# A change to a kernel

A Trainium2 kernel in Tile for eight cores. Each change is traced through the code before it is run; then its result is given, and at the end why.

## The inputs

From the reference program:

~~~python
D_MODEL = 2048
BATCH = 1
SEQ = 256
DEPTH = 1
HEAD_DIM = D_MODEL // 16
FOX_HEADS = 6
SWA_HEADS = 6
SWA_KV_HEADS = 2
MEM_HEADS = 4
MEM_LEN = 256
WINDOW = 128
Q_BLOCK = 128
D_FF = 5632
EPS = 1e-6
NEG_INF = -1e30
FOX_W = FOX_HEADS * HEAD_DIM
SWA_Q_W = SWA_HEADS * HEAD_DIM
SWA_KV_W = SWA_KV_HEADS * HEAD_DIM
MEM_W = MEM_HEADS * HEAD_DIM
MIX_WIDTH = FOX_W + SWA_Q_W + MEM_W
IN_SPLITS = [FOX_W, FOX_W, FOX_W, FOX_HEADS, SWA_Q_W, SWA_KV_W, SWA_KV_W, MEM_W]
IN_WIDTH = int(sum(IN_SPLITS))
IN_CUTS = [int(c) for c in np.cumsum(IN_SPLITS)[:-1]]
kernel_name = "hybrid_fox_swa_memory_macaron"
_drawn_inputs = setup_float32
def setup_float32(seed: int = 0) -> dict:
    key = jax.random.key(0)
    ks = jax.random.split(key, 32)
    f32 = jnp.float32
    def w(k, shape, fan_in):
        return jax.random.normal(k, shape, f32) * (fan_in ** -0.5)
    def gain(k, shape):
        return 1.0 + 0.02 * jax.random.normal(k, shape, f32)
    L = DEPTH
    return {
        "x": jax.random.normal(ks[0], (BATCH, SEQ, D_MODEL), f32),
        "mem": jax.random.normal(ks[1], (BATCH, MEM_LEN, D_MODEL), f32),
        "ffn1_norm": gain(ks[2], (L, D_MODEL)),
        "ffn1_gate": w(ks[3], (L, D_MODEL, D_FF), D_MODEL),
        "ffn1_up": w(ks[4], (L, D_MODEL, D_FF), D_MODEL),
        "ffn1_down": w(ks[5], (L, D_FF, D_MODEL), D_FF),
        "mix_norm": gain(ks[6], (L, D_MODEL)),
        "mem_norm": gain(ks[7], (L, D_MODEL)),
        "w_in": w(ks[8], (L, D_MODEL, IN_WIDTH), D_MODEL),
        "forget_bias": jax.random.uniform(ks[9], (L, FOX_HEADS), f32, 1.0, 4.0),
        "w_mem_k": w(ks[10], (L, D_MODEL, MEM_W), D_MODEL),
        "w_mem_v": w(ks[11], (L, D_MODEL, MEM_W), D_MODEL),
        "fox_q_gain": gain(ks[12], (L, HEAD_DIM)),
        "fox_k_gain": gain(ks[13], (L, HEAD_DIM)),
        "swa_q_gain": gain(ks[14], (L, HEAD_DIM)),
        "swa_k_gain": gain(ks[15], (L, HEAD_DIM)),
        "swa_sinks": jax.random.normal(ks[16], (L, SWA_HEADS), f32),
        "mem_q_gain": gain(ks[17], (L, HEAD_DIM)),
        "mem_k_gain": gain(ks[18], (L, HEAD_DIM)),
        "w_out": w(ks[19], (L, MIX_WIDTH, D_MODEL), MIX_WIDTH),
        "ffn2_norm": gain(ks[20], (L, D_MODEL)),
        "ffn2_gate": w(ks[21], (L, D_MODEL, D_FF), D_MODEL),
        "ffn2_up": w(ks[22], (L, D_MODEL, D_FF), D_MODEL),
        "ffn2_down": w(ks[23], (L, D_FF, D_MODEL), D_FF),
    }
def setup_float32(seed=0):
    import zlib
    import numpy as np
    out = dict(_drawn_inputs(seed))
    spreads = {}
    factors = {'ffn1_norm': 6.214,
     'mix_norm': 6.513,
     'mem_norm': 8.0,
     'fox_q_gain': 8.0,
     'fox_k_gain': 8.0,
     'swa_q_gain': 8.0,
     'swa_k_gain': 8.0,
     'swa_sinks': 103.597,
     'mem_q_gain': 8.0,
     'mem_k_gain': 8.0,
     'ffn2_norm': 7.552}
    for name, (base, spread) in spreads.items():
        noise = np.random.default_rng([zlib.crc32(name.encode()), seed]).standard_normal(out[name].shape)
        drawn = base * np.exp(spread * noise) if base else spread * noise
        out[name] = __import__('jax').numpy.asarray(drawn.astype(out[name].dtype))
    for name, factor in factors.items():
        out[name] = (out[name] * factor).astype(out[name].dtype)
    return out
def setup_inputs():
    return {k: jnp.asarray(v).astype(jnp.bfloat16) for k, v in setup_float32(0).items()}
~~~

## The kernel

This version passes the check below. Parts that the changes do not touch are left out, as marked.

~~~python
import numpy as np
import ml_dtypes
from contextlib import ExitStack
from concourse import bass, mybir
AF = mybir.ActivationFunctionType
ALU = mybir.AluOpType
AX = mybir.AxisListType
f16 = mybir.dt.float16
bf16 = mybir.dt.bfloat16
f32 = mybir.dt.float32
G8 = [list(range(8))]
EPS = 1e-6
NEG = -1e30
AXES = ("core_a", "core_b", "hbm")
FC = 704
HS = 16.0
AHEAD = 760 * 1024
LNEXP = "natural_log_exp_and_others"
SILU = "silu_and_others"
# ... lines 20 to 26 stand in the diff
        "w_mem_v": (None, None, ("core_b", "hbm")),
        "mem": (None, AXES, None),
        "mix_norm": (None, AXES),
        "ffn2_norm": (None, AXES),
    }
COL0 = (0, 256, 768, 1024, 1536, 1792, 512, 1280)
COL1 = (3078, 3334, 2310, 2822, 3846, 2048, 3590, 2566)
TYPE0 = ("fq", "fq", "fk", "fk", "v", "v", "fq", "fk")
TYPE1 = ("sk", "v", "sq", "sq", "mq", "v", "mq", "sq")
# ... lines 36 to 43 left out
TYPES = ("fq", "fk", "sq", "sk", "mq", "mk")
def core_table():
    slopes = (2.0 ** (-8.0 * np.arange(1, 7) / 6)).astype(np.float32)
    t = np.zeros((8, 128, 48), np.float32)
    for c in range(8):
        r = t[c]
        for b, ty in enumerate((TYPE0[c], TYPE1[c])):
# ... lines 51 to 58 left out
        if h0 is None:
# ... lines 60 to 62 left out
            for R in range(8):
# ... lines 64 to 76 left out
        for R in range(8):
# ... lines 78 to 86 left out
def kernel(tc, ins, outs):
    nc = tc.nc
    out = outs[0]
    V, S, T, SY, PO = nc.vector, nc.scalar, nc.tensor, nc.sync, nc.gpsimd
# ... lines 91 to 96 left out
    d_mask = nc.inline_tensor(np.concatenate([causal, sprev, full], 1).astype(ml_dtypes.bfloat16), name="c_mask")
    jj_ = np.arange(256)
    negu = np.stack([np.where((tb * 128 + p)[:, None] <= jj_[None, :], -1.0, 0.0) for tb in range(2)], 1)
    d_negu = nc.inline_tensor(negu.astype(np.float16), name="c_negu")
# ... lines 101 to 103 left out
    with ExitStack() as es:
        sb = es.enter_context(tc.sbuf_pool(name="sb", bufs=1))
# ... lines 106 to 108 left out
        def bank(tag, shape, dt=f32, name=None):
            return pp.tile(shape, dt, tag=tag, name=name or tag)
        def t_(name, shape, dt=f32, tag=None):
            return sb.tile(shape, dt, tag=tag or name, name=name)
        loads = []
        def load(o, i, **kw):
            ld = SY.dma_start(out=o, in_=i, **kw)
            ahead = 0
            for prev, size in reversed(loads):
                ahead += size
                if ahead >= AHEAD + size:
                    tc.add_manual_dep(ld.ins, prev.ins.name, mybir.DependencyInfo(mybir.DependencyClass.Sync, mybir.DependencyReason.DATA), reason="load pacing")
                    break
            loads.append((ld, 2 * int(np.prod(o.shape))))
            return ld
        queue = []
        def pump(n, after):
            for i in range(n):
                if queue:
                    ld = queue.pop(0)()
                    if i == 0:
                        tc.add_manual_dep(ld.ins, after.ins.name, mybir.DependencyInfo(mybir.DependencyClass.Sync, mybir.DependencyReason.DATA), reason="loads behind the exchange")
        def rng(eng, e, lo, hi):
            return eng.snap(e).with_bounds(min_val=lo, max_val=hi) if not isinstance(e, int) else e
        def rstd_(o, i, n, bias=None):
            S.activation(o, i, AF.Ln, scale=1.0 / n, bias=bias if bias is not None else 0.0)
            S.activation(o, o, AF.Exp, scale=-0.5)
# ... lines 136 to 138 left out
        xs = [t_(f"xs{tb}", [128, 2048], bf16) for tb in range(2)]
        SY.dma_start(out=xs[0][:, 0:512], in_=xv[:, 0, 0:512])
        grow1 = t_("grow1", [16, 128], bf16)
        S.dma_start(out=grow1[:], in_=ins["ffn1_norm"][0].rearrange("(k p) -> k p", p=128))
        identb = t_("identb", [128, 128], bf16)
        S.dma_start(out=identb[:], in_=d_identb[:, :])
        pidp = PO.partition_id()
        pidv = V.partition_id()
        tab = t_("tab", [128, 48])
        PO.dma_start(out=tab[:], in_=d_tab[bass.ds(pidp, 1), :, :].rearrange("c p n -> (c p) n"))
        ident32 = t_("ident32", [128, 128])
        PO.dma_start(out=ident32[:], in_=d_ident32[:, :])
        grow = t_("grow", [10, 128], bf16)
        PO.dma_start(out=grow[0:2], in_=ins["mix_norm"][0].rearrange("(k p) -> k p", p=128))
        PO.dma_start(out=grow[2:4], in_=ins["ffn2_norm"][0].rearrange("(k p) -> k p", p=128))
        for n, nm in enumerate(("fox_q_gain", "fox_k_gain", "swa_q_gain", "swa_k_gain", "mem_q_gain", "mem_k_gain")):
            PO.dma_start(out=grow[4 + n:5 + n], in_=ins[nm][0:1, :])
        gmemb = t_("gmemb", [128, 4, 4], bf16)
        PO.dma_start(out=gmemb[:], in_=ins["mem_norm"][0].rearrange("(q p j) -> p q j", q=4, j=4))
        pos = t_("pos", [128, 2])
        PO.dma_start(out=pos[:], in_=d_pos[:, :])
        fbs = t_("fbs", [128, 12], bf16)
        PO.dma_start(out=fbs[:, 0:6], in_=ins["forget_bias"][0:1, :].to_broadcast([128, 6]))
        PO.dma_start(out=fbs[:, 6:12], in_=ins["swa_sinks"][0:1, :].to_broadcast([128, 6]))
        wgu, mix = {}, {}
        def load_x(tb, c0, c1):
            load(xs[tb][:, c0:c1], xv[:, tb, c0:c1])
        def gu_tiles(ffn, ci, ks):
            w = t_(f"wgu{ffn}_{ci}", [128, 4, 2 * FC], bf16, tag=f"wgu{ci}")
            mx = t_(f"wmx{ffn}_{ci}", [128, 4, 2, 64], bf16, tag=f"wmx{ci}")
            for n, k in enumerate(ks):
                wgu[ffn, k] = (w, n, mx)
            mix[ffn, ci] = (mx, w[:].rearrange("p k (a f) -> p k a f", a=2))
            return w
        def load_gu(ffn, ci, ks, hs=(0, 2)):
            w = wgu[ffn, ks[0]][0]
            for h in hs:
                for part, nm in enumerate(("gate", "up")):
                    src = ins[f"ffn{ffn}_{nm}"][0].rearrange("(k p) f -> p k f", p=128)
                    k0 = ks[h]
                    sl = src[:, k0:k0 + 2, :] if ks[1] - ks[0] == 1 else src[:, k0:k0 + 3:2, :]
                    load(w[:, h:h + 2, part * FC:(part + 1) * FC], sl)
        def mix_copy(ffn, ci, h):
            mx, wv_ = mix[ffn, ci]
            V.tensor_copy(mx[:, h:h + 2], wv_[:, h:h + 2, :, 640:704])
        CH1 = [[4 * c + i for i in range(4)] for c in range(4)]
        CH2 = [[0, 2, 4, 6], [8, 10, 12, 14], [1, 3, 5, 7], [9, 11, 13, 15]]
        for c in range(4):
            gu_tiles(1, c, CH1[c])
        ms = t_("ms", [128, 512], bf16)
# ... lines 189 to 193 left out
        load_x(1, 512, 1024)
        load_gu(1, 1, CH1[1], (0,))
        load_x(0, 1024, 2048)
        load_gu(1, 1, CH1[1], (2,))
        load_x(1, 1024, 2048)
        load_gu(1, 2, CH1[2], (0,))
        for q in range(4):
# ... lines 201 to 237 stand in the diff
        for c in range(4):
            gu_tiles(2, c, CH2[c])
        def late_loads():
            for c in range(4):
                ks = CH2[c]
                w = wgu[2, ks[0]][0]
                for h in (0, 2):
# ... lines 245 to 264 stand in the diff
        V.memset(onesh[:], 1.0)
        ones32 = t_("ones32", [128, 128])
        V.memset(ones32[:], 1.0)
        epst = t_("epst", [128, 1])
        V.memset(epst[:], EPS)
        mhalf = t_("mhalf", [128, 1])
        V.memset(mhalf[:], -0.5)
        sendq = [t_(f"sendq{h}", [128, 10, 128], f16) for h in range(2)]
        for h in range(2):
            PO.memset(sendq[h][:], 0.0)
        pw = bank("t0", [128, 128], f32, "pw")
# ... lines 276 to 284 stand in the diff
        PO.tensor_tensor(t18[:, 12:18], tab[:, 30:36], fbs[:, 6:12], op=ALU.mult)
        lfb = [t_(f"lfb{h}", [128, 2, 128], f16) for h in range(2)]
        lfs = t_("lfs", [128, 2, 128], f16)
        def split16(dst, col, nm, E=PO):
            lo = t_(nm, [128, 1])
            E.tensor_scalar(dst[:, 0, :], ones32[:], col, None, op0=ALU.mult)
            E.tensor_tensor(lo[:], col, dst[:, 0, 0:1], op=ALU.subtract)
# ... lines 292 to 294 left out
        PO.memset(selc[:], 0.0)
        for r0 in (0, 64):
            PO.tensor_scalar(selc[r0:r0 + 48], onesb[0:48], tab[0:48, 46:47], None, op0=ALU.mult)
        ccol = t_("ccol", [48, 2, 2])
        PO.tensor_scalar(ccol[:, :, 0], tab[0:48, 16:18], 1.0 / 2048, None, op0=ALU.mult)
        PO.tensor_scalar(ccol[:, :, 1], tab[0:48, 16:18], EPS / 8, None, op0=ALU.mult)
        stgb = t_("stgb", [112, 2, 128], bf16)
        PO.memset(stgb[:], 0.0)
        for b in range(2):
            PO.tensor_scalar(isq[:, b, :], onesb[:], tab[:, 14 + b:15 + b], None, op0=ALU.mult)
        split16(lfs, tab[:, 40:41], "lfsw")
        S.preload_act_table_set(LNEXP)
        pg1 = bank("t1", [128, 16], bf16, "pg1")
        T.transpose(pg1[:], grow1[:], identb[0:16, 0:16])
        g1 = t_("g1", [128, 16])
        V.tensor_copy(g1[:], pg1[:])
        xg1 = [t_(f"xg1_{h}", [128, 16, 128], f16) for h in range(2)]
        ssqx = t_("ssqx", [128, 2, 2])
        def x_part(h, c):
            parts = ((0, 2, 0), (2, 4, 1)) if h == 0 and c == 0 else ((0, 4, 0),)
            for n, (a, b, act) in enumerate(parts):
                pt = bank(f"t{(n + c) % 2}", [128, b - a, 128], bf16, f"pt{h}{c}{a}")
                for i in range(a, b):
                    k = 4 * c + i
                    T.transpose(pt[:, i - a, :], xs[h][:, k * 128:(k + 1) * 128], identb[:])
# ... lines 320 to 330 left out
        def gu_banks(ffn):
            return [[bank(f"b{3 * h + i}", [128, 4, 128], f32, f"gu{ffn}_{h}_{i}") for i in range(3)] for h in range(2)]
        class GateUp:
# ... lines 334 to 340 left out
            def go(self, ks, ups=(0, 1)):
                for up in ups:
                    for k in ks:
                        for n in range(up, 10, 2):
                            self.mm(n, k)
                        self.fresh = False
                if 1 in ups:
                    for k in ks:
                        self.mm(10, k)
            def finish(self, ks, order, rbc, hl):
                pend = None
                for b in order:
                    for n in range(4 * b, min(4 * b + 4, 11)):
                        for k in ks:
                            self.mm(n, k, k == ks[-1])
                    G = self.banks[b]
                    u = tp.tile([128, 2, 128], f16, tag="u16", name="u16")
                    t1 = tp.tile([128, 2, 128], f32, tag="t1", name="t1")
                    t2 = tp.tile([128, 2, 128], f16, tag="t2", name="t2")
                    S.activation(u[:], G[:, 1:4:2, :] if b < 2 else G[:, 1:3, :], AF.Copy, scale=1.0 / HS)
                    V.tensor_tensor(t1[:], G[:, 0:3:2, :], rbc.unsqueeze(1).to_broadcast([128, 2, 128]), op=ALU.mult)
                    if pend is not None:
                        yield pend[0], pend[1]()
                    if b < 2:
                        S.activation(t2[:], t1[:], AF.Silu)
                    else:
                        S.activation(t2[:, 0, :], t1[:, 0, :], AF.Silu)
                        S.activation(t2[64:128, 1, :], t1[0:64, 1, :], AF.Silu)
                    def mult(b=b, u=u, t2=t2):
                        if b < 2:
                            return V.tensor_tensor(hl[:, 2 * b:2 * b + 2, :], u[:], t2[:], op=ALU.mult)
                        V.tensor_tensor(hl[:, 4, :], u[:, 0, :], t2[:, 0, :], op=ALU.mult)
                        return V.tensor_tensor(hl[0:64, 5, :], u[64:128, 1, :], t2[64:128, 1, :], op=ALU.mult)
                    pend = (b, mult)
                yield pend[0], pend[1]()
        gu1 = [GateUp(1, b, lambda k, h=h: xg1[h][:, k, :]) for h, b in enumerate(gu_banks(1))]
        hl1 = [t_(f"hl1_{h}", [128, 6, 128], f16, tag=f"hl{h}") for h in range(2)]
# ... lines 378 to 384 left out
        def bcast(cc, sem, o, i, then=0, **kw):
            inc = cc.remote_dma_broadcast_einops(o, i, remote_sem=cc.sems[sem], **kw)
            if then:
                pump(then, PO.memset(tick[:], 0.0))
            cc.wait_inc(cc.sems[sem], inc, acquire=[o])
        x_part(0, 0)
        mix_copy(1, 0, 0)
        gu1[0].go([0, 1], (0,))
        x_part(1, 0)
        gu1[0].go([0, 1], (1,))
# ... lines 395 to 410 left out
        pg = bank("t0", [128, 10], bf16, "pg")
        T.transpose(pg[:], grow[:], identb[0:10, 0:10])
# ... lines 413 to 415 left out
        ssm = t_("ssm", [128, 1])
        jkm = t_("jkm", [128, 512], bf16, tag="mn")
        S.activation(jkm[:], ms[:], AF.Square, accum_out=ssm[:])
        r32 = t_("r32", [128, 32], tag="warm")
        V.tensor_reduce(r32[:], ident32[:].rearrange("p (q r) -> p r q", q=4), axis=AX.X, op=ALU.add)
        same = t_("same", [128, 4, 32], tag="stgn")
        V.tensor_copy(same[:], r32[:].unsqueeze(1).to_broadcast([128, 4, 32]))
# ... lines 423 to 432 stand in the diff
        rstd_(rcm[:], pq[:], 2048, epst[:])
        mn = t_("mn", [128, 512], f16)
        V.tensor_scalar(mn[:], ms[:], rcm[:], None, op0=ALU.mult)
        pair(0, 5)
        pb = bank("t0", [128, 256], f32, "pb")
        T.matmul(pb[:], onesh[:], dg[:].rearrange("p a b -> p (a b)"), start=True, stop=True)
        rbc1 = t_("rbc1", [128, 256])
        V.tensor_copy(rbc1[:], pb[:])
# ... lines 441 to 464 stand in the diff
        V.tensor_reduce(sel[:], t18[:].rearrange("p (a b) -> p a b", a=3), axis=AX.X, op=ALU.add)
        sink = t_("sink", [128, 2, 2])
        for s in range(2):
            PO.tensor_scalar(sink[:, :, s], pos[:], tab[:, 41 + s:42 + s], sel[:, 1 + s:2 + s], op0=ALU.mult, op1=ALU.add)
            PO.tensor_scalar(sink[:, :, s], sink[:, :, s], tab[:, 43 + s:44 + s], None, op0=ALU.add)
# ... lines 470 to 522 stand in the diff
                T.matmul(pst[:, 0, :], onesb[:, 0:6], sq[:, d, :], start=(d == 0), stop=False, skip_group_check=True)
            for d in range(2):
# ... lines 525 to 533 stand in the diff
            def __init__(self, h, tags, ftag):
                self.h = h
                self.pj = [bank(tags[b], [128, 2, 128], f32, f"pj{h}_{b}") for b in range(2)]
                self.pF = bank(ftag, [128, 4, 128], f32, f"pF{h}")
                self.sq = t_(f"sqp{h}", [128, 4, 128], bf16, tag="sqp")
                for b in range(2):
                    w = t_(f"stgn{h}{b}", [48, 128], tag="stgn")
                    V.tensor_scalar(w[:], stg[h][:, 0, :], ccol[:, b, 0:1], ccol[:, b, 1:2], op0=ALU.mult, op1=ALU.add)
                    V.tensor_copy(stgb[0:48, b, :], w[:])
                    V.tensor_tensor(stgb[64:112, b, :], w[:], stgb[0:48, b, :], op=ALU.subtract)
            def mms(self, b, a):
                for k in range(16):
                    T.matmul(self.pj[b][:, a, :], wp[b][:, k, a * 128:(a + 1) * 128], hx[self.h][:, k // 2, k % 2, :], start=(a == 0 and k == 0), stop=(k == 15), skip_group_check=True)
                if a:
                    S.activation(self.sq[:, 2 * b:2 * b + 2, :], self.pj[b][:], AF.Square)
            def norm(self, b):
                pF, sq, pj = self.pF, self.sq, self.pj[b]
                fac = t_(f"fac{self.h}{b}", [128, 2, 128], tag="fac")
                T.matmul(pF[:, 2 * b:2 * b + 2, :], selc[:], stgb[:, b, :].unsqueeze(1).to_broadcast([112, 2, 128]), start=(b == 1), stop=False, skip_group_check=True)
                T.matmul(pF[:, 2 * b:2 * b + 2, :].rearrange("p a t -> p (a t)"), isq[:, b, :], sq[:, 2 * b:2 * b + 2, :].rearrange("p a t -> p (a t)"), start=False, stop=True, skip_group_check=True)
                rstd_(fac[:], pF[:, 2 * b:2 * b + 2, :], 128)
                if b == 0:
                    return V.scalar_tensor_tensor(sendq[self.h][:, bass.ds(e0, 2), :], pj[:], hg[:, 0:1], fac[:], op0=ALU.mult, op1=ALU.mult)
                for a in range(2):
                    dst = sendq[self.h][:, bass.ds(e1[a], 3), :][:, 0:3:2, :]
                    r = V.scalar_tensor_tensor(dst, pj[:, a:a + 1, :].to_broadcast([128, 2, 128]), hg[:, 1:2], fac[:, a:a + 1, :].to_broadcast([128, 2, 128]), op0=ALU.mult, op1=ALU.mult)
                return r
        def gates(h, tag):
            pc = bank(tag, [128, 2], f32, f"pc{h}")
            T.matmul(pc[:, 0:1], stg[h][:, 0, :], tab[0:48, 46:47], start=True, stop=False, skip_group_check=True)
            T.matmul(pc[:, 1:2], stg[h][:, 1, :], tab[0:48, 45:46], start=False, stop=True, skip_group_check=True)
            rc = t_(f"rc{h}", [128, 1])
            z = t_(f"z{h}", [128, 3])
            rstd_(rc[:], pc[:, 0:1], 2048, epst[:])
            S.activation(z[:, 0:1], pc[:, 1:2], AF.Identity, scale=rc[:], bias=sel[:, 0:1])
            S.activation(z[:, 1:2], z[:, 0:1], AF.Abs)
            S.activation(z[:, 1:2], z[:, 1:2], AF.Exp, scale=-1.0)
# ... lines 571 to 600 left out
        def mem_v():
            pmt = bank("b1", [128, 2, 128], f16, "pmt")
            for mb in range(2):
                T.transpose(pmt[:, mb, :], mvT[:, mb * 128:(mb + 1) * 128], ident16[:])
            V.tensor_copy(vt[0][:, 2:4, :], pmt[:])
            V.tensor_copy(vt[1][:, 2, :], pmt[:, 1, :])
# ... lines 607 to 616 left out
        sc, pr, ptp, pT = {}, {}, {}, {}
        def prior(h, tag):
            w0 = 128 + 128 * h
            s = bank(tag, [128, w0 + 256], f32, f"sc{h}")
            sc[h] = s
            o = 128 * h
            T.matmul(s[:, 0:w0], identb[:], mk0[:, o:o + w0], start=True, stop=False, skip_group_check=True)
            T.matmul(s[:, w0:w0 + 256], identb[:], mk1[:, 256 * h:256 * h + 256], start=False, stop=False, skip_group_check=True)
            for hl in range(2):
                T.matmul(s[:, w0:w0 + 256], lfs[:, hl, :], negut[:, 0, :], start=False, stop=False, skip_group_check=True)
                T.matmul(s[:, w0 + 128:w0 + 256], lfs[:, hl, :], negut[:, 1, 128:256], start=False, stop=False, skip_group_check=True)
        def decay0(h):
            s = sc[h]
            for hl in range(2):
                for tb in range(h + 1):
                    T.matmul(s[:, 128 * tb:128 * (h + 1)], lfb[tb][:, hl, :], negut[:, tb, 128 * tb:128 * (h + 1)], start=False, stop=False, skip_group_check=True)
        def scores(h, vtag):
# ... lines 634 to 659 left out
            for n, sl in enumerate(parts):
                V.tensor_tensor(rs[:, n:n + 1], rs[:, n:n + 1], e[:, n:n + 1], op=ALU.add)
                V.reciprocal(rs[:, n:n + 1], rs[:, n:n + 1])
                V.tensor_scalar(pr[h][:, sl], pr[h][:, sl], rs[:, n:n + 1], None, op0=ALU.mult)
        oT = [t_(f"oT{h}", [128, 2, 128], f16) for h in range(2)]
        def attend_t(h, ttag):
            n = 3 + h
            pt = bank(ttag, [128, n, 128], f16, f"ptp{h}")
            for i in range(n):
                T.transpose(pt[:, i, :], pr[h][:, i * 128:(i + 1) * 128], ident16[:])
            w = t_(f"pT{h}", [128, n, 128], f16)
            V.tensor_copy(w[:], pt[:])
            pT[h] = w
        def attend(h, otag):
            n, w = 3 + h, pT[h]
            po = bank(otag, [128, 2, 128], f32, f"po{h}")
            for tb in range(h + 1):
                T.matmul(po[:, 0, :], vt[tb][:, 0, :], w[:, tb, :], start=(tb == 0), stop=(tb == h), skip_group_check=True)
            v_lo = flat(vt[0])[:, bass.ds(v2, 128)]
            v_hi = flat(vt[0])[:, bass.ds(v3, 128)] if h == 0 else flat(vt[1])[:, bass.ds(v2, 128)]
            T.matmul(po[:, 1, :], v_lo, w[:, h + 1, :], start=False, stop=False, skip_group_check=True)
            T.matmul(po[:, 1, :], v_hi, w[:, h + 2, :], start=False, stop=True, skip_group_check=True)
            return S.activation(oT[h][:], po[:], AF.Copy)
        def kmap(s, R):
            swa = SWA0[R] if s == 0 else SWA1[R]
            if swa is not None:
                return 6 + swa
            return R if s == 0 else 12 + R
        x2 = t_("x2", [128, 2, 256], f16)
        xg3 = [t_(f"xg3_{h}", [128, 2, 128], f16) for h in range(2)]
# ... lines 690 to 692 left out
        def outproj(h, cc, mixr, hy, sem):
            ts = slice(h * 128, h * 128 + 128)
            py = bank("t0", [128, 2, 128], f32, f"py{h}")
            for d in range(2):
                for s in range(2):
                    for R in range(8):
# ... lines 699 to 705 stand in the diff
            return sq
        def stats_x2(h, cc, stg2, sem, sq):
            pst = bank("t1", [1, 128], f32, f"pst2_{h}")
            for d in range(2):
                T.matmul(pst[:], onesb[:, 0:1], sq[:, d, :], start=(d == 0), stop=(d == 1))
            V.tensor_copy(st2[h][:], pst[:])
            bcast(cc, sem, stg2[:], st2[h][:], repeat="R p t -> S (R p) t")
        def rstd2(h, stg2):
            pb2 = bank("t1", [128, 132], f32, f"pb2_{h}")
            T.matmul(pb2[:, 128:129], stg2[:], ones32[0:8, 0:1], start=True, stop=True, skip_group_check=True)
            V.tensor_scalar(rc2[h][:], pb2[:, 128:129], 1.0 / 2048, EPS, op0=ALU.mult, op1=ALU.add)
            PO.tensor_tensor(rc2[h][:], rc2[h][:], mhalf[:], op=ALU.pow)
            dg2 = t_(f"dg2_{h}", [128, 128], f16, tag="stgn")
            V.tensor_scalar(dg2[:], ident16[:], rc2[h][:], None, op0=ALU.mult)
            V.tensor_scalar(rc2[h][:], rc2[h][:], HS / 2, None, op0=ALU.mult)
            return pb2, dg2
        def rbc2_(h, pb2, dg2):
            T.matmul(pb2[:, 0:128], onesh[:], dg2[:], start=True, stop=True, skip_group_check=True)
            V.tensor_copy(rbc2[h][:], pb2[:, 0:128])
        x2T = [t_(f"x2T{h}", [128, 256], tag=f"k{h + 1}") for h in range(2)]
        def x2_t(h):
            px = bank(f"t{h}", [128, 256], f16, f"px{h}")
# ... lines 728 to 744 stand in the diff
        pA = Proj(0, ("b0", "b1"), "b2")
        pA.mms(1, 0)
        pA.mms(1, 1)
        pA.mms(0, 0)
# ... lines 749 to 792 stand in the diff
        def last2(h, cc):
            for n, (b, _) in enumerate(gu2[h].finish(CH2[3], (2, 0, 1), rbc2[h][:], hh[h])):
                bcast(cc, 4 * h + b, ha[h][b][:], hh[h][:, 2 * b:2 * b + 2, :], repeat="R p j t -> S p R j t")
                if h == 0 and n == 0:
                    stats_x2(1, cc, stg2[1], 9, sq)
        def pair_rows(h):
# ... lines 799 to 830 stand in the diff
        rbc2_(1, *r2)
        pair_rows(0)
        last2(1, cc)
        x2_t(1)
        ob = [t_(f"ob{h}", [128, 256], bf16, tag=("sqm", "mvT")[h]) for h in range(2)]
        def down2(h, cc):
            pe = bank(f"t{h}", [128, 256], f32, f"pe{h}")
            for jj in (4, 5, 0, 1, 2, 3):
                for r in range(8 if jj < 5 else 4):
                    lhs = ha[h][jj // 2][:, r if jj < 5 else 2 * r, jj % 2, :]
                    T.matmul(pe[:], lhs, late_wd2(jj, r), start=(jj == 4 and r == 0), stop=(jj == 3 and r == 7), skip_group_check=True)
            V.scalar_tensor_tensor(ob[h][:], pe[:], rc2[h][:], x2T[h][:], op0=ALU.mult, op1=ALU.add)
            for q in range(1 + h):
                ps = slice(64 * q, 64 * q + 64) if h else slice(0, 128)
                bcast(cc, 4 * h + 3 + q, og[h][ps], ob[h][ps], repeat="R p f -> S p R f")
                SY.dma_start(out=out[0, h * 128 + ps.start:h * 128 + ps.stop, :].rearrange("p (r d) -> p r d", r=8), in_=og[h][ps])
        down2(0, cc)
        pair_rows(1)
        down2(1, cc)
        c3.__exit__(None, None, None)
~~~

## The check

Each version is built for the chip and then run in the instruction-level simulator with its race detector on. The run must end, and the outputs must be finite and agree with the reference within bounds. A version can fail by a data race, a semaphore race, a deadlock, NaN or inf, wrong values, a read of memory that it has not written, or a refusal by the build. The simulator fills memory that was never written with NaN and refuses most reads of bytes that still belong to an earlier tile. Tile gives a tile its slot at its first write; tiles of one tag take their slots in the order in which the code first writes them, while other ready work may be reordered; a deadlock over slots is found when the kernel is built.

## Change 1, to the kernel above

~~~diff
--- before.py
+++ after.py
@@ -20,7 +20,7 @@
 def input_shard_spec():
     col = (None, None, AXES)
     return {
-        "ffn1_gate": col, "ffn1_up": col, "ffn1_down": (None, AXES, None),
+        "ffn1_gate": col, "ffn1_up": col, "ffn1_down": col,
         "ffn2_gate": col, "ffn2_up": col, "ffn2_down": col,
         "w_out": col,
         "w_mem_k": (None, None, ("core_b", "hbm")),
@@ -201,37 +201,45 @@
             load(ms[32 * q:32 * q + 32], ins["mem"][0][:, 512 * q:512 * q + 512])
         load_gu(1, 2, CH1[2], (2,))
         load_gu(1, 3, CH1[3])
-        masks = t_("masks", [128, 3, 128], bf16)
-        load(masks[:], d_mask[:, :].rearrange("p (a b) -> p a b", a=3))
-        negut = t_("negut", [128, 2, 256], f16)
-        load(negut[:], d_negu[:, :, :])
         xown = t_("xown", [128, 2, 256], bf16)
         load(xown[:], xv[:, :, bass.ds(pid * 256, 256)])
         w_in = ins["w_in"][0]
         wf = t_("wf", [128, 2, 6], bf16)
         load(wf[:], w_in[bass.ds(pid * 256, 256), 2304:2310].rearrange("(a p) f -> p a f", p=128))
-        wd1 = []
-        for dc in range(4):
-            w = t_(f"wd1_{dc}", [128, 6, 512], bf16, tag=f"wd{dc}")
-            cs = slice(dc * 512, dc * 512 + 512)
-            PO.memset(w[64:128, 5, :], 0.0)
-            load(w[:, 0:3, :], ins["ffn1_down"][0][0:384, cs].rearrange("(j p) d -> p j d", p=128))
-            load(w[:, 3:5, :], ins["ffn1_down"][0][384:640, cs].rearrange("(j p) d -> p j d", p=128))
-            load(w[0:64, 5, :], ins["ffn1_down"][0][640:704, cs])
-            wd1.append(w)
+        def down_loads(ffn):
+            src = ins[f"ffn{ffn}_down"][0].rearrange("(r f) d -> f r d", f=FC)
+            w2 = [t_(f"wd{ffn}_{i}", [128, 12, 256], bf16, tag=f"wd{i}") for i in range(4)]
+            slots = {(5, r): (0, r) for r in range(4)}
+            todo = {}
+            n = 4
+            for jj in range(5):
+                for h in (0, 4):
+                    i, o = divmod(n, 12)
+                    todo[jj, h] = lambda i=i, o=o, jj=jj, h=h: load(w2[i][:, o:o + 4, :], src[128 * jj:128 * jj + 128, h:h + 4])
+                    for r in range(4):
+                        slots[jj, h + r] = (i, o + r)
+                    n += 4
+            for n, h in enumerate((0, 4)):
+                todo[5, h] = lambda n=n: load(w2[0][64 * n:64 * n + 64, 0:4, :], src[640:704, n:8:2])
+            order = [todo[jj, h] for jj in (4, 5, 0, 1, 2, 3) for h in (0, 4)]
+            return order, lambda jj, r: w2[slots[jj, r][0]][:, slots[jj, r][1], :]
+        order1, wd1 = down_loads(1)
+        for ld in order1[:6]:
+            ld()
+        queue += order1[6:]
         wi = w_in.rearrange("(k p) f -> p k f", p=128)
         wp = [t_(f"wp{b}", [128, 16, 256], bf16) for b in range(2)]
         for b, cols in ((1, COL1), (0, COL0)):
             off = rng(SY, steps(pid, cols), 0, 4102 - 256)
             for h in (0, 8):
-                ld = lambda b=b, h=h, off=off: load(wp[b][:, h:h + 8, :], wi[:, h:h + 8, bass.ds(off, 256)])
-                if b == 1:
-                    ld()
-                else:
-                    queue.append(ld)
+                queue.append(lambda b=b, h=h, off=off: load(wp[b][:, h:h + 8, :], wi[:, h:h + 8, bass.ds(off, 256)]))
         wm = [t_(f"wm{n}", [128, 4, 4, 128], bf16) for n in range(2)]
         for n, nm in enumerate(("w_mem_k", "w_mem_v")):
             queue.append(lambda n=n, nm=nm: load(wm[n][:], ins[nm][0].rearrange("(q p j) f -> p q j f", q=4, j=4)))
+        masks = t_("masks", [128, 3, 128], bf16)
+        queue.append(lambda: load(masks[:], d_mask[:, :].rearrange("p (a b) -> p a b", a=3)))
+        negut = t_("negut", [128, 2, 256], f16)
+        queue.append(lambda: load(negut[:], d_negu[:, :, :]))
         wo = t_("wo", [128, 16, 256], bf16)
         for h in (0, 8):
             queue.append(lambda h=h: load(wo[:, h:h + 8, :], ins["w_out"][0][128 * h:128 * h + 1024].rearrange("(k p) f -> p k f", p=128)))
@@ -245,20 +253,9 @@
                     for part, nm in enumerate(("gate", "up")):
                         src = ins[f"ffn2_{nm}"][0].rearrange("(k p) f -> p k f", p=128)
                         queue.append(lambda w=w, h=h, part=part, src=src, k0=ks[h]: load(w[:, h:h + 2, part * FC:(part + 1) * FC], src[:, k0:k0 + 3:2, :]))
-            src = ins["ffn2_down"][0].rearrange("(r f) d -> f r d", f=FC)
-            w2 = [t_(f"wd2_{i}", [128, 12, 256], bf16, tag=f"wd{i}") for i in range(4)]
-            n = 4
-            slots = {(5, r): (0, r) for r in range(4)}
-            for jj in range(5):
-                for h in (0, 4):
-                    i, o = divmod(n, 12)
-                    queue.append(lambda i=i, o=o, jj=jj, h=h: load(w2[i][:, o:o + 4, :], src[128 * jj:128 * jj + 128, h:h + 4]))
-                    for r in range(4):
-                        slots[jj, h + r] = (i, o + r)
-                    n += 4
-            queue.append(lambda: load(w2[0][0:64, 0:4, :], src[640:704, 0:8:2]))
-            queue.append(lambda: load(w2[0][64:128, 0:4, :], src[640:704, 1:8:2]))
-            return lambda jj, r: w2[slots[jj, r][0]][:, slots[jj, r][1], :]
+            order2, where = down_loads(2)
+            queue.extend(order2)
+            return where
         onesb = t_("onesb", [128, 128], bf16)
         V.memset(onesb[:], 1.0)
         onesh = t_("onesh", [128, 128], f16)
@@ -276,9 +273,7 @@
         for i in range(34):
             T.matmul(pw[:], warm[:], warm[:], start=True, stop=True)
         ident16 = t_("ident16", [128, 128], f16)
-        identr = t_("identr", [128, 128], bf16)
         PO.tensor_copy(ident16[:], identb[:])
-        PO.tensor_scalar(identr[:], identb[:], 2.0 / HS, None, op0=ALU.mult)
         t18 = t_("t18", [128, 18])
         PO.tensor_tensor(t18[:, 0:6], tab[:, 18:24], fbs[:, 0:6], op=ALU.mult)
         PO.tensor_tensor(t18[:, 6:12], tab[:, 24:30], fbs[:, 6:12], op=ALU.mult)
@@ -423,10 +418,15 @@
         ssx = t_("ssx", [128, 2])
         V.tensor_reduce(ssx[:], ssqx[:], axis=AX.X, op=ALU.add)
         rcx = t_("rcx", [128, 2])
-        rstd_(rcx[:], ssx[:], 2048, epst[:])
+        sdx = t_("sdx", [128, 2])
+        S.activation(sdx[:], ssx[:], AF.Ln, scale=1.0 / 2048, bias=epst[:])
+        S.activation(rcx[:], sdx[:], AF.Exp, scale=-0.5)
+        S.activation(sdx[:], sdx[:], AF.Exp, scale=0.5)
         dg = t_("dg", [128, 2, 128], f16, tag="k1")
+        dgs = t_("dgs", [128, 2, 128], f16)
         for tb in range(2):
             V.tensor_scalar(dg[:, tb, :], ident16[:], rcx[:, tb:tb + 1], None, op0=ALU.mult)
+            V.tensor_scalar(dgs[:, tb, :], ident16[:], sdx[:, tb:tb + 1], 2.0 / HS, op0=ALU.mult, op1=ALU.mult)
         pq = bank("t1", [128, 1], f32, "pq")
         T.matmul(pq[:], same[:].rearrange("p q r -> p (q r)"), ssm[:], start=True, stop=True)
         rcm = t_("rcm", [128, 1])
@@ -441,24 +441,36 @@
         gmix8 = t_("gmix8", [128, 2])
         PO.tensor_scalar(gmix8[:], gt[:, 0:2], HS / 2, None, op0=ALU.mult)
         gf2 = gt[:, 2:4]
-        gfx = t_("gfx", [128, 2])
-        PO.tensor_scalar(gfx[:], gf2, HS / 2, None, op0=ALU.mult)
         hgt = t_("hgt", [128, 14])
         hg = t_("hg", [128, 2])
         for b in range(2):
             PO.tensor_tensor(hgt[:, 7 * b:7 * b + 6], tab[:, 7 * b:7 * b + 6], gt[:, 4:10], op=ALU.mult)
             PO.tensor_copy(hgt[:, 7 * b + 6:7 * b + 7], tab[:, 7 * b + 6:7 * b + 7])
-        mk0 = t_("mk0", [128, 384], bf16)
-        mk1 = t_("mk1", [128, 512], bf16)
-        PO.tensor_copy(mk0[:, 0:128], masks[:, 0, :])
-        PO.tensor_scalar(mk0[:, 128:256], masks[:, 1, :], tab[:, 36:37], None, op0=ALU.mult)
-        PO.tensor_copy(mk0[:, 256:384], masks[:, 0, :])
-        for n, m in enumerate((0, 2, 1, 0)):
-            PO.tensor_scalar(mk1[:, n * 128:(n + 1) * 128], masks[:, m, :], tab[:, 37:38], None, op0=ALU.mult)
         pair(0, 6)
+        pm = bank("t1", [128, 4, 128], f16, "pm")
+        for j in range(4):
+            T.transpose(pm[:, j, :], mn[:, j::4], ident16[:])
+        mtl = t_("mtl", [128, 4, 4, 32], f16, tag="k2")
+        V.tensor_tensor(mtl[:], pm[:].rearrange("p j (q r) -> p j q r", q=4), gmemb[:].rearrange("p q j -> p j q").unsqueeze(3).to_broadcast([128, 4, 4, 32]), op=ALU.mult)
+        hx = [t_(f"hx{h}", [128, 8, 2, 128], f16) for h in range(2)]
+        stg = [t_(f"stg{h}", [48, 2, 128]) for h in range(2)]
+        rq = [t_(f"rq{h}", [128, 8, 128], f16) for h in range(2)]
+        mixr = [t_(f"mixr{h}", [128, 8, 2, 128], f16, tag=("ms", "mn")[h]) for h in range(2)]
+        hy = [t_(f"hy{h}", [128, 8, 2, 128], f16, tag=("xs0", "hy1")[h]) for h in range(2)]
+        stg2 = [t_(f"stg2_{h}", [8, 128]) for h in range(2)]
+        mT = t_("mT", [128, 8, 4, 4, 32], f16)
+        hb = t_("hb", [128, 8, 2, 128], f16, tag="xs1")
+        mTh = mT[:].rearrange("p r j q m -> p (r j q m)").rearrange("p (n r j t) -> p n r j t", n=2, r=8, j=2)
+        ha1 = [[mTh[:, 0], mTh[:, 1], hx[1][:]], [hb[:], hy[1][:], mixr[1][:]]]
+        c1 = tc.collective(replica_groups=G8, shared_outs=[t[:] for p_ in (hx, stg, rq, mixr, hy) for t in p_] + [mT[:], hb[:], stg2[0][:]], sems=18)
+        cc = c1.__enter__()
         S.preload_act_table_set(SILU)
         mix_copy(1, 3, 2)
-        for _ in gu1[0].finish([14, 15], (0, 1, 2), rbc1[:, 0:128], hl1[0]):
+        def last1(h):
+            for b, _ in gu1[h].finish([14, 15], (2, 0, 1), rbc1[:, 128 * h:128 * h + 128], hl1[h]):
+                bcast(cc, (0, 1, 13, 15, 16, 17)[3 * h + b], ha1[h][b], hl1[h][:, 2 * b:2 * b + 2, :], then=8 if (h, b) == (0, 1) else 0, repeat="R p j t -> S p R j t")
+                yield b
+        for _ in last1(0):
             pass
         V.tensor_reduce(hg[:], hgt[:].rearrange("p (a b) -> p a b", a=2), axis=AX.X, op=ALU.add)
         sel = t_("sel", [128, 3])
@@ -470,53 +482,36 @@
         nsink = t_("nsink", [128, 2, 2])
         PO.tensor_scalar(nsink[:], sink[:], -1.0, None, op0=ALU.mult)
         pair(1, 4)
-        pm = bank("t1", [128, 4, 128], f16, "pm")
-        for j in range(4):
-            T.transpose(pm[:, j, :], mn[:, j::4], ident16[:])
-        mtl = t_("mtl", [128, 4, 4, 32], f16, tag="k2")
-        V.tensor_tensor(mtl[:], pm[:].rearrange("p j (q r) -> p j q r", q=4), gmemb[:].rearrange("p q j -> p j q").unsqueeze(3).to_broadcast([128, 4, 4, 32]), op=ALU.mult)
-        hx = [t_(f"hx{h}", [128, 8, 2, 128], f16) for h in range(2)]
-        stg = [t_(f"stg{h}", [48, 2, 128]) for h in range(2)]
-        snd = [t_(f"snd{h}", [128, 16, 128], f16, tag=f"xs{h}") for h in range(2)]
-        rq = [t_(f"rq{h}", [128, 8, 128], f16) for h in range(2)]
-        mixr = [t_(f"mixr{h}", [128, 8, 2, 128], f16, tag=("ms", "mn")[h]) for h in range(2)]
-        hy = [t_(f"hy{h}", [128, 8, 2, 128], f16, tag=("xg1_0", "hy1")[h]) for h in range(2)]
-        rv = hy
-        stg2 = [t_(f"stg2_{h}", [8, 128]) for h in range(2)]
-        mT = t_("mT", [128, 8, 4, 4, 32], f16)
-        c1 = tc.collective(replica_groups=G8, shared_outs=[t[:] for p_ in (hx, stg, rq, mixr, hy) for t in p_] + [mT[:], stg2[0][:]], sems=15)
-        cc = c1.__enter__()
-        DB = (("t0", "t1", "b0", "b1"), ("b3", "b4", "b5", "b3"))
-        pds = {}
-        def down_group(h, g, ds=range(4)):
-            if (h, g) not in pds:
-                pds[h, g] = bank(DB[h][g], [128, 4, 128], f32, f"pd{h}_{g}")
-            pd = pds[h, g]
-            ts = slice(h * 128, h * 128 + 128)
-            for jj in range(6):
-                for d in ds:
-                    T.matmul(pd[:, d, :], wd1[g][:, jj, d * 128:(d + 1) * 128], hl1[h][:, jj, :], start=(jj == 0 and d == 0), stop=(jj == 5), skip_group_check=True)
-            if 3 not in ds:
-                return
-            V.tensor_tensor(snd[h][:, 4 * g:4 * g + 4, :], pd[:], rbc1[:, ts].unsqueeze(1).to_broadcast([128, 4, 128]), op=ALU.mult)
+        pd1 = {}
+        def pair_rows1(h):
+            S.activation(ha1[h][2][64:128, 0:8:2, 1, :], ha1[h][2][0:64, 1:8:2, 1, :], AF.Copy)
+        def down1(h, jjs, tag=None):
+            if h not in pd1:
+                pd = pd1[h] = bank(tag, [128, 2, 128], f32, f"pd{h}")
+                for d in range(2):
+                    T.matmul(pd[:, d, :], xown[:, h, d * 128:(d + 1) * 128], dgs[:, h, :], start=(d == 0), stop=False, skip_group_check=True)
+            pd = pd1[h]
+            for jj in jjs:
+                for r in range(8 if jj < 5 else 4):
+                    hid = ha1[h][jj // 2][:, r if jj < 5 else 2 * r, jj % 2, :]
+                    for d in range(2):
+                        T.matmul(pd[:, d, :], wd1(jj, r)[:, d * 128:(d + 1) * 128], hid, start=False, stop=(jj == 3 and r == 7), skip_group_check=True)
         x1 = t_("x1", [128, 2, 256])
-        x1g = t_("x1g", [128, 2, 256], f16, tag="masks")
+        x1g = t_("x1g", [128, 2, 256], f16, tag="xg1_0")
         xg2 = [t_(f"xg2_{h}", [128, 2, 128], f16) for h in range(2)]
         st1 = [t_(f"st1_{h}", [6, 2, 128]) for h in range(2)]
-        def reduce_x1(h, tag):
+        def reduce_x1(h, then=0):
             ts = slice(h * 128, h * 128 + 128)
-            pd = bank(tag, [128, 2, 128], f32, f"pr{h}")
-            pdf = pd[:].rearrange("p a t -> p (a t)")
+            pd = pd1[h]
+            rb = rbc1[:, ts]
             for d in range(2):
-                T.matmul(pd[:, d, :], xown[:, h, d * 128:(d + 1) * 128], identr[:], start=(d == 0), stop=False, skip_group_check=True)
-            for R in range(8):
-                T.matmul(pdf, ident16[:], rv[h][:, R].rearrange("p a t -> p (a t)"), start=False, stop=(R == 7), skip_group_check=True)
-            V.tensor_tensor(xg2[h][:], pd[:], gmix8[:].unsqueeze(2).to_broadcast([128, 2, 128]), op=ALU.mult)
-            bcast(cc, 2 + h, hx[h][:], xg2[h][:], repeat="R p a t -> S p R a t")
+                V.scalar_tensor_tensor(xg2[h][:, d, :], pd[:, d, :], gmix8[:, d:d + 1], rb, op0=ALU.mult, op1=ALU.mult)
+            bcast(cc, 2 + h, hx[h][:], xg2[h][:], then=then, repeat="R p a t -> S p R a t")
+            V.scalar_tensor_tensor(x1[:, :, ts], pd[:], HS / 2, rb.unsqueeze(1).to_broadcast([128, 2, 128]), op0=ALU.mult, op1=ALU.mult)
             sq = tp.tile([128, 2, 128], bf16, tag="sq1", name="sq1")
-            S.activation(sq[:], pd[:], AF.Square, scale=HS / 2)
-            return sq, pd
-        def stats_x1(h, stag, sq, pd, then=0):
+            S.activation(sq[:], x1[:, :, ts], AF.Square)
+            return sq
+        def stats_x1(h, stag, sq, then=0):
             ts = slice(h * 128, h * 128 + 128)
             pst = bank(stag, [6, 2, 128], f32, f"pst{h}")
             for d in range(2):
@@ -525,9 +520,8 @@
                 T.matmul(pst[:, 1, :], wf[:, d, :], xg2[h][:, d, :], start=False, stop=(d == 1), skip_group_check=True)
             V.tensor_copy(st1[h][:], pst[:])
             bcast(cc, 4 + h, stg[h][:], st1[h][:], then=then, repeat="R p a t -> S (R p) a t")
-            S.activation(x1[:, :, ts], pd[:], AF.Copy, scale=HS / 2)
             for d in range(2):
-                S.activation(x1g[:, d, ts], pd[:, d, :], AF.Copy, scale=gfx[:, d:d + 1])
+                S.activation(x1g[:, d, ts], x1[:, d, ts], AF.Copy, scale=gf2[:, d:d + 1])
         e0 = rng(V, steps(pidv, DST0), 0, 6)
         e1 = [rng(V, steps(pidv, [x[a] for x in DST1]), 0, 7) for a in range(2)]
         class Proj:
@@ -699,7 +693,7 @@
                         T.matmul(py[:, d, :], wo[:, kmap(s, R), d * 128:(d + 1) * 128], mixr[:, R, s, :], start=(d == 0 and s == 0 and R == 0), stop=(s == 1 and R == 7), skip_group_check=True)
             for d in range(2):
                 V.scalar_tensor_tensor(xg3[h][:, d, :], py[:, d, :], gf2[:, d:d + 1], x1g[:, d, ts], op0=ALU.mult, op1=ALU.add)
-            bcast(cc, sem, hy[:], xg3[h][:], then=(0, 100)[h], repeat="R p a t -> S p R a t")
+            bcast(cc, sem, hy[:], xg3[h][:], then=(4, 100)[h], repeat="R p a t -> S p R a t")
             V.tensor_tensor(x2[:, :, ts], py[:], x1[:, :, ts], op=ALU.add)
             sq = tp.tile([128, 2, 128], bf16, tag="sq1", name="sq2")
             S.activation(sq[:], x2[:, :, ts], AF.Square)
@@ -728,17 +722,16 @@
             for d in range(2):
                 T.transpose(px[:, d * 128:(d + 1) * 128], x2[:, d, h * 128:(h + 1) * 128], ident16[:])
             S.activation(x2T[h][:], px[:], AF.Copy)
-        late_wd2 = late_loads()
-        for g in range(4):
-            down_group(0, g)
-        bcast(cc, 0, rv[0][:], snd[0][:], then=2, rearrange="R p (S a) t -> S p R a t")
         pair(1, 5)
+        pair_rows1(0)
+        down1(0, (4, 5), "t0")
+        down1(0, (0,))
         pair(1, 6)
-        rA = reduce_x1(0, "t0")
-        last = gu1[1].finish([14, 15], (0, 1, 2), rbc1[:, 128:256], hl1[1])
+        down1(0, (1, 2, 3))
+        sq = reduce_x1(0, then=2)
+        last = last1(1)
         next(last)
-        stats_x1(0, "t1", *rA)
-        bcast(cc, 14, mT[:].rearrange("p r j q m -> p r (j q m)"), mtl[:].rearrange("p j q m -> p (j q m)"), then=3, repeat="R p f -> S p R f")
+        stats_x1(0, "t1", sq)
         for _ in last:
             pass
         S.preload_act_table_set(LNEXP)
@@ -749,44 +742,47 @@
         pA.norm(1)
         pA.mms(0, 1)
         pA.norm(0)
-        bcast(cc, 6, rq[0][:], sendq[0][:, 0:8], then=7, rearrange="R p S t -> S p R t")
+        bcast(cc, 6, rq[0][:], sendq[0][:, 0:8], rearrange="R p S t -> S p R t")
+        bcast(cc, 14, mT[:].rearrange("p r j q m -> p r (j q m)"), mtl[:].rearrange("p j q m -> p (j q m)"), then=4, repeat="R p f -> S p R f")
         gates(0, "t1")
+        mk0 = t_("mk0", [128, 384], bf16)
+        mk1 = t_("mk1", [128, 512], bf16)
+        PO.tensor_copy(mk0[:, 0:128], masks[:, 0, :])
+        PO.tensor_scalar(mk0[:, 128:256], masks[:, 1, :], tab[:, 36:37], None, op0=ALU.mult)
+        PO.tensor_copy(mk0[:, 256:384], masks[:, 0, :])
+        for n, m in enumerate((0, 2, 1, 0)):
+            PO.tensor_scalar(mk1[:, n * 128:(n + 1) * 128], masks[:, m, :], tab[:, 37:38], None, op0=ALU.mult)
+        pair_rows1(1)
+        down1(1, (4, 5), "b3")
+        down1(1, (0, 1, 2, 3))
+        late_wd2 = late_loads()
+        sq = reduce_x1(1, then=4)
         mem_k()
+        stats_x1(1, "t1", sq, then=4)
         prior(0, "b2")
         mem_kn()
         mem_vp()
         decay0(0)
         scores(0, "t0")
-        down_group(1, 0)
-        mem_v()
-        down_group(1, 1)
-        attend_t(0, "t1")
-        down_group(1, 2, (0, 1))
-        attend(0, "t0")
-        bcast(cc, 8, mixr[0][:], oT[0][:], repeat="R p s t -> S p R s t")
-        down_group(1, 2, (2, 3))
-        down_group(1, 3)
-        bcast(cc, 1, rv[1][:], snd[1][:], then=1, rearrange="R p (S a) t -> S p R a t")
-        sq = outproj(0, cc, mixr[0], hy[0], 10)
-        rB = reduce_x1(1, "b3")
-        mix_copy(2, 0, 0)
-        mix_copy(2, 0, 2)
-        stats_x2(0, cc, stg2[0], 12, sq)
-        x2_t(0)
-        stats_x1(1, "t1", *rB, then=6)
-        gu2 = [GateUp(2, b, lambda k, h=h: hy[h][:, k // 2, k % 2, :]) for h, b in enumerate(gu_banks(2))]
-        gu2[0].go(CH2[0][:2])
         pB = Proj(1, ("b4", "b5"), "b3")
         pB.mms(1, 0)
         pB.mms(1, 1)
+        mem_v()
+        attend_t(0, "t1")
         pB.mms(0, 0)
+        attend(0, "t0")
+        bcast(cc, 8, mixr[0][:], oT[0][:], then=2, repeat="R p s t -> S p R s t")
         pB.norm(1)
         pB.mms(0, 1)
-        mix_copy(2, 1, 0)
-        mix_copy(2, 1, 2)
         pB.norm(0)
-        bcast(cc, 7, rq[1][:], sendq[1][:, 0:8], then=3, rearrange="R p S t -> S p R t")
+        bcast(cc, 7, rq[1][:], sendq[1][:, 0:8], then=2, rearrange="R p S t -> S p R t")
         gates(1, "t1")
+        prior(1, "b3")
+        sq = outproj(0, cc, mixr[0], hy[0], 10)
+        stats_x2(0, cc, stg2[0], 12, sq)
+        decay0(1)
+        scores(1, "b5")
+        gu2 = [GateUp(2, b, lambda k, h=h: hy[h][:, k // 2, k % 2, :]) for h, b in enumerate(gu_banks(2))]
         hh = [t_(f"hh{h}", [128, 6, 128], f16, tag=f"hl{h}") for h in range(2)]
         ha = [[t_(f"ha{h}_{b}", [128, 8, 2, 128], f16, tag=((("ms", "mn")[h], f"wp{h}", f"wm{h}"))[b]) for b in range(3)] for h in range(2)]
         og = [t_(f"og{h}", [128, 8, 256], bf16, tag=f"hx{h}") for h in range(2)]
@@ -799,32 +795,32 @@
             S.activation(ha[h][2][64:128, 0:8:2, 1, :], ha[h][2][0:64, 1:8:2, 1, :], AF.Copy)
         for h in range(2):
             PO.memset(hh[h][64:128, 5, :], 0.0)
-        prior(1, "b3")
+        mix_copy(2, 0, 0)
+        mix_copy(2, 0, 2)
+        gu2[0].go(CH2[0][:2])
+        attend_t(1, "b4")
+        x2_t(0)
         gu2[0].go(CH2[0][2:])
-        gu2[0].go(CH2[1][:1])
-        decay0(1)
-        mix_copy(2, 2, 0)
-        mix_copy(2, 2, 2)
-        scores(1, "b5")
-        gu2[0].go(CH2[1][1:])
-        gu2[0].go(CH2[2][:1])
-        attend_t(1, "b4")
-        gu2[0].go(CH2[2][1:2])
-        mix_copy(2, 3, 0)
-        mix_copy(2, 3, 2)
-        r2 = rstd2(0, stg2[0])
         attend(1, "b5")
         bcast(cc, 9, mixr[1][:], oT[1][:], then=3, repeat="R p s t -> S p R s t")
-        gu2[0].go(CH2[2][2:3])
+        mix_copy(2, 1, 0)
+        mix_copy(2, 1, 2)
+        r2 = rstd2(0, stg2[0])
+        gu2[0].go(CH2[1][:2])
         rbc2_(0, *r2)
         sq = outproj(1, cc, mixr[1], hy[1], 11)
         c1.__exit__(None, None, None)
         c3 = tc.collective(replica_groups=G8, shared_outs=[o[:] for h in range(2) for o in (*ha[h], og[h])] + [stg2[1][:]], sems=10, stream="second")
         cc = c3.__enter__()
         S.preload_act_table_set(SILU)
-        gu2[0].go(CH2[2][3:])
+        gu2[0].go(CH2[1][2:])
+        gu2[1].go(CH2[0])
+        mix_copy(2, 2, 0)
+        mix_copy(2, 2, 2)
+        gu2[0].go(CH2[2])
+        mix_copy(2, 3, 0)
+        mix_copy(2, 3, 2)
         last2(0, cc)
-        gu2[1].go(CH2[0])
         gu2[1].go(CH2[1])
         r2 = rstd2(1, stg2[1])
         gu2[1].go(CH2[2])
~~~

### Trace

1. The hunks, in diff order.
- `input_shard_spec`: `ffn1_down` becomes `col`, so each core holds 5632 rows by 256 columns.
- Loads: `down_loads(ffn)` on tags wd0 to wd3. Six `wd1` loads go out at once. The other six, all of `wp`, `masks` and `negut` join `queue`. `late_loads` reuses the helper.
- `identr` and `gfx` go. `sdx` and `dgs` come.
- `pm`, `mtl` and the collective move up. `hy[0]` takes tag xs0, `hb` takes xs1, and `ha1` views `mT`, `hx[1]`, `hb`, `hy[1]`, `mixr[1]`. There are 18 semaphores.
- `down1` on banks t0 and b3 replaces `down_group`. `reduce_x1`, `stats_x1` and the pumps are altered.
- The tail is reordered: `mk0`/`mk1`, `pB`, `prior(1)`, `gu2`.

2. Do the weight slots agree with the reads? The counter starts at n=4. jj=0 gives (0,4) and (0,8); jj=1 gives (1,0) and (1,4); jj=2 gives (1,8) and (2,0); jj=3 gives (2,4) and (2,8); jj=4 gives (3,0) and (3,4). For jj=5, `src[640:704, n:8:2]` puts ranks 0,2,4,6 in rows 0–63 and 1,3,5,7 in rows 64–127 of slots 0–3. `pair_rows1` copies the odd ranks' rows 0–63 into rows 64–127 of the even ranks, and `down1` reads rank `2 * r`. Both halves agree. The lambdas bind `i, o, jj, h, n` as defaults.

3. Is every queued load issued before its reader? The queue starts as six wd1, wp1 twice, wp0 twice, wm twice, masks, negut, wo twice.
- `then=8` at (0,1), the last block of order (2,0,1): six wd1 and both wp1. `down1(0, ...)` and `pA.mms(1, ...)` come after.
- `reduce_x1(0, then=2)`: both wp0, before `pA.mms(0, 0)`.
- Semaphore 14, `then=4`: wm, wm, masks, negut. `mk0` is written after that, `prior` later still.
- `late_loads` then adds 16 gate/up and 12 down loads. `then=4` pops wo, wo and 2 of these; the next pumps bring the count to 6, 8, 10, 14; `then=3` at semaphore 9 makes all 16 plus one down load; `then=100` takes the rest.
- `gu2[0].go(CH2[0][:2])` needs 4 and finds 14; chunk 3 is first read after semaphore 9. Every reader has its writer.

4. Do the wd tags deadlock? `late_loads()` stands after `down1(1, (0, 1, 2, 3))`, the last reader of wd1, and its down loads are popped still later. Gate/up tiles replace wgu tiles whose last reader is `last1(1)`, also earlier.

5. Arithmetic of the residual. `sdx` holds ln(ms), `rcx` is exp(-0.5·), then `sdx` becomes exp(+0.5·). `dgs` is a diagonal of sd·2/16. The first two matmuls give x·sd·2/16, and multiplying by `rb` restores x·2/16; HS/2 = 8 gives x. The down product, times `rb` and 8, matches the former scaling. `xg2` carries `gmix8`, which includes HS/2. `x1g` is x1·gf2, equal to the former `gfx` form. bf16 stationary against f16 moving also occurs in `wp` by `hx`.

6. Flags in `pd`: `start=(d == 0)` clears the bank once. d=1 finds clear bits and overwrites, then all else accumulates, as the Trainium skill's PSUM page states for a zero region of one bank. Nothing else starts in t0 before `reduce_x1(0)` reads it on the printed lines. `pair(1, 5)` and `pair(1, 6)` have left-out bodies; by then `ssqx` has been reduced for both halves, so the input transposes with t banks are past.

7. Banks afterwards. `pst0` takes t1 after `pm`; `pA` takes b0 to b2 after `last1(0)`; pd1 takes b3 after `last1(1)` and is fully read in `reduce_x1(1)`, before `mem_k`. `pst1` takes t1 between `mem_k` and `mem_kn`. Whether a t1 tile is held across there lies in left-out lines. `pB` on b4, b5, b3 finishes before `prior(1, "b3")`; b4 and b5 serve `attend_t(1)` and `attend(1)` before `gu2[1].go(CH2[0])`. Tag order is consistent.

8. Does the collective's entry wait on a tile that is still needed? `mixr` takes ms and mn; `mn` is last read by `pm`, now ahead of the entry. `hy[0]` and `hb` take xs0 and xs1, last read by the x transposes and their statistics. Sizes: 8·2·128·2 = 4096 bytes against 2048·2. `x1g` takes xg1_0 after `finish` on half 0. These close.

9. Semaphores: 0, 1, 13, 15, 16, 17 for the hidden blocks; 2 to 9, 10, 11, 12 and 14 elsewhere. Each is used once and the highest is 17 of 18.

10. Can a peer overwrite a shared buffer while another core still reads it? `hx[1]` is `ha1[0][2]`, rewritten by semaphore 3. A core's reads in `down1(0)` feed its `xg2[0]`, sent on 2; each core waits on 2 before it can form `xg2[1]` and send on 3. Closed by data. `hy[1]` and `mixr[1]` are rewritten by 11 and 9, which depend on `hx[1]` from all cores, hence on every `down1(1)`. `mT` is different: semaphore 14 sends `mtl`, ready long before, so no data chain holds it. It is written after semaphore 2's `cc.wait_inc` and after semaphore 6's send of `sendq[0]`, which needs all of `hx[0]`. The local write of `mT` also follows local reads. If the collective's operations hold their written order, every peer has finished `down1(0)`. The printed lines show nothing that lets 14 pass 2, though the ordering inside the helper is not printed.

11. Unwritten bytes: block 2 sends `hl1[:, 4:6, :]`, including rows 64–127 of column 5. The old `down_group` already read those rows at jj=5 against zero weights, and NaN times zero would have failed, so a left-out line writes them.

12. New operands: `scalar_tensor_tensor` has one PSUM tensor, one SBUF tensor and a pointer or immediate scalar, on VectorE. GpSimd gets no PSUM operand. Net SBUF growth is about dgs 512 less identr 256 bytes per partition; the wd slots stay 6144 bytes.

13. Weighing: no certain fault on any schedule was met. The riskiest new access is the semaphore 14 broadcast into `mT`, which peers read as `ha1[0]`; the wait inside `reduce_x1(0, then=2)` ahead of it closes it. Second is t1 across `mem_k`. The forecast is a pass.

Verdict before the run: it passes the check (chance of passing: 73 in 100).

### Result

The version passed the check.

## Why change 1 passed

A near version deadlocked:

~~~text
concourse.bass_interp.DeadlockException: Deadlock detected!
Tile masks_192 (needed by I-1104, InstDMACopy from kernel.py::115) is waiting for a slot of tag 'masks' (without tag= or offset=, a tile's tag is its name) of pool 'sb' (bufs=1); all of that tag's slots are held by x1g_777.
If the tiles on a line above must be live at the same time, raise bufs= for their tag or give some of them another tag.
Core 0, ins I-1105, InstDMACopy from kernel.py::115 deadlocked waiting for instruction I-1104, InstDMACopy from kernel.py::115 to start in instruction I-1105
[cut]
~~~

From that version to this one:

~~~diff
--- before.py
+++ after.py
@@ -480,11 +480,4 @@
             PO.tensor_scalar(sink[:, :, s], pos[:], tab[:, 41 + s:42 + s], sel[:, 1 + s:2 + s], op0=ALU.mult, op1=ALU.add)
             PO.tensor_scalar(sink[:, :, s], sink[:, :, s], tab[:, 43 + s:44 + s], None, op0=ALU.add)
-        mk0 = t_("mk0", [128, 384], bf16)
-        mk1 = t_("mk1", [128, 512], bf16)
-        PO.tensor_copy(mk0[:, 0:128], masks[:, 0, :])
-        PO.tensor_scalar(mk0[:, 128:256], masks[:, 1, :], tab[:, 36:37], None, op0=ALU.mult)
-        PO.tensor_copy(mk0[:, 256:384], masks[:, 0, :])
-        for n, m in enumerate((0, 2, 1, 0)):
-            PO.tensor_scalar(mk1[:, n * 128:(n + 1) * 128], masks[:, m, :], tab[:, 37:38], None, op0=ALU.mult)
         nsink = t_("nsink", [128, 2, 2])
         PO.tensor_scalar(nsink[:], sink[:], -1.0, None, op0=ALU.mult)
@@ -505,5 +498,5 @@
                         T.matmul(pd[:, d, :], wd1(jj, r)[:, d * 128:(d + 1) * 128], hid, start=False, stop=(jj == 3 and r == 7), skip_group_check=True)
         x1 = t_("x1", [128, 2, 256])
-        x1g = t_("x1g", [128, 2, 256], f16, tag="masks")
+        x1g = t_("x1g", [128, 2, 256], f16, tag="xg1_0")
         xg2 = [t_(f"xg2_{h}", [128, 2, 128], f16) for h in range(2)]
         st1 = [t_(f"st1_{h}", [6, 2, 128]) for h in range(2)]
@@ -753,4 +746,11 @@
         bcast(cc, 14, mT[:].rearrange("p r j q m -> p r (j q m)"), mtl[:].rearrange("p j q m -> p (j q m)"), then=4, repeat="R p f -> S p R f")
         gates(0, "t1")
+        mk0 = t_("mk0", [128, 384], bf16)
+        mk1 = t_("mk1", [128, 512], bf16)
+        PO.tensor_copy(mk0[:, 0:128], masks[:, 0, :])
+        PO.tensor_scalar(mk0[:, 128:256], masks[:, 1, :], tab[:, 36:37], None, op0=ALU.mult)
+        PO.tensor_copy(mk0[:, 256:384], masks[:, 0, :])
+        for n, m in enumerate((0, 2, 1, 0)):
+            PO.tensor_scalar(mk1[:, n * 128:(n + 1) * 128], masks[:, m, :], tab[:, 37:38], None, op0=ALU.mult)
         pair_rows1(1)
         down1(1, (4, 5), "b3")
~~~

The easiest place to break it is the slot of tag "masks". In the starting kernel `load(masks[:], ...)` ran at the top, so `x1g` could take that tag after the last reader of `masks`. This change queues the load, and it is popped only by the `then=4` pump of the broadcast on semaphore 14. `stats_x1(0, "t1", sq)`, which first writes `x1g`, stands before that broadcast.

The near version kept `tag="masks"` on `x1g`. `x1g` then took the single slot first and held it for its reader in `outproj`. Its message names the holder, not the reader: `masks_192` waits and the slots "are held by x1g_777". The loop probably closes through the load queue: `outproj` needs `wo` and, through `prior`, `negut`, whose loads follow that of `masks` on `SY`, and I-1105 waits for I-1104 to start. The copies into `mk0` stand before the load in the near version, so they do not show that link; the message names only the slot and the two DMAs.

Here `x1g` has `tag="xg1_0"`. That tile's last printed reader is `gu1[0]` in `last1(0)`, and `hy[0]` has moved to `xs0`. The copies into `mk0` and `mk1` now follow the pump that issues the load. Moving only the copies would leave the slot order as it was (not run). The rule, first write takes the slot, is Tile's and the message shows it.

On a chip. No chip run of this version is shown, and a pass in the simulator leaves that open.

The trace in hindsight. Steps 3 and 8 decided it: `masks` before `mk0`, `x1g` on `xg1_0`; the tag "masks" was never tested.
Step 3: `gu2[0].go(CH2[0][:2])` "needs 4": it needs 2 loads; the `mix_copy` pair before it needs 4.
Step 10: "each core waits on 2 before it can form xg2[1]": `xg2[1]` comes from `ha1[1]`, `wd1`, `xown`, `dgs`, `gmix8` and `rbc1`, without `hx[0]`, so "Closed by data" is false for `hx[1]` as well. `cc.wait_inc` only declares, so step 13's "the wait inside" `reduce_x1` "closes it" is false too; semaphore 6's source, needing all of `hx[0]`, protects only if sends keep order.
Step 12: growth omits the masks slot, 1024 to 768, so the net is about 0.
Steps 6, 7, 8, 10 and 11 lean on left-out lines; the pass settles them for the simulator only.

To carry over. When a load is moved from the start into a queue, compare its new place of issue with the first write of every other tile sharing its tag, and check that its readers follow the pump that issues it.
